# A change to a kernel

A Trainium2 kernel in raw Bass for eight cores. Each change is traced through the code before it is run; then its result is given, and at the end why.

## The inputs

From the reference program:

~~~python
D_MODEL = 1024
BATCH = 8
SEQ = 2048
DEPTH = 1
DEC_BATCH = 128
DEC_SEQ = 8
D_CONV = 512
CONV_WIDTH = 31
HG_HEADS = 4
HG_DK = 128
HG_DV = 128
D_HGRN = HG_HEADS * HG_DK
MEM_HEADS = 4
MEM_HEAD_DIM = 128
D_MEM = MEM_HEADS * MEM_HEAD_DIM
N_MEM = 256
N_BRANCH = 3
D_FF = -(-(8 * D_MODEL) // (3 * 256)) * 256
CHUNK = 32
EPS = 1e-6
D_IN = 2 * D_CONV + 4 * D_HGRN + D_MEM + N_BRANCH * D_MODEL
def setup_inputs(seed: int = 0) -> dict:
    key = jax.random.key(seed)
    ks = iter(jax.random.split(key, 32))
    def nrm(shape, scale):
        return jax.random.normal(next(ks), shape, jnp.float32) * scale
    def gain(shape):
        return 1.0 + nrm(shape, 0.02)
    return {
        'x_prompt': nrm((BATCH, SEQ, D_MODEL), 1.0),
        'x_sample': nrm((DEC_BATCH, DEC_SEQ, D_MODEL), 1.0),
        'mem_prompt': nrm((BATCH, N_MEM, D_MODEL), 1.0),
        'state_conv': nrm((DEPTH, DEC_BATCH, CONV_WIDTH - 1, D_CONV), 0.5),
        'state_hgrn': nrm((DEPTH, DEC_BATCH, HG_HEADS, HG_DK, HG_DV), 0.3),
        'cache_mem_k': nrm((DEPTH, DEC_BATCH, N_MEM, MEM_HEADS, MEM_HEAD_DIM), 1.0),
        'cache_mem_v': nrm((DEPTH, DEC_BATCH, N_MEM, MEM_HEADS, MEM_HEAD_DIM), 1.0),
        'norm_pre_mix': gain((DEPTH, D_MODEL)),
        'norm_post_mix': gain((DEPTH, D_MODEL)),
        'norm_pre_ffn': gain((DEPTH, D_MODEL)),
        'norm_post_ffn': gain((DEPTH, D_MODEL)),
        'w_in': nrm((DEPTH, D_MODEL, D_IN), D_MODEL ** -0.5),
        'conv_w': nrm((DEPTH, CONV_WIDTH, D_CONV), CONV_WIDTH ** -0.5),
        'conv_b': nrm((DEPTH, D_CONV), 0.02),
        'conv_ln_g': gain((DEPTH, D_CONV)),
        'conv_ln_b': nrm((DEPTH, D_CONV), 0.02),
        'w_conv_out': nrm((DEPTH, D_CONV, D_MODEL), D_CONV ** -0.5),
        'hg_lb_logits': nrm((DEPTH + 1, D_HGRN), 0.5),
        'hg_norm_g': gain((DEPTH, HG_DV)),
        'w_hg_out': nrm((DEPTH, D_HGRN, D_MODEL), D_HGRN ** -0.5),
        'mem_norm_g': gain((DEPTH, D_MODEL)),
        'w_mem_kv': nrm((DEPTH, D_MODEL, 2 * D_MEM), D_MODEL ** -0.5),
        'w_mem_out': nrm((DEPTH, D_MEM, D_MODEL), D_MEM ** -0.5),
        'w_out': nrm((DEPTH, D_MODEL, D_MODEL), D_MODEL ** -0.5),
        'w_ffn_gate': nrm((DEPTH, D_MODEL, D_FF), D_MODEL ** -0.5),
        'w_ffn_up': nrm((DEPTH, D_MODEL, D_FF), D_MODEL ** -0.5),
        'w_ffn_down': nrm((DEPTH, D_FF, D_MODEL), D_FF ** -0.5),
    }
~~~

## The kernel

This version passes the check below. Parts that the changes do not touch are left out, as marked.

~~~python
from contextlib import ExitStack
import numpy as np
import ml_dtypes
import concourse.bass as bass
import concourse.mybir as mybir
from concourse.bass_utils import run_bass_kernel_spmd
F32 = mybir.dt.float32
BF16 = mybir.dt.bfloat16
AF = mybir.ActivationFunctionType
ALU = mybir.AluOpType
AX = mybir.AxisListType
EPS = 1e-6
# ... lines 13 to 20 left out
class Count:
    def __init__(self, sem, name, step, known, seen):
        self.sem, self.name, self.step, self.known, self.seen, self.n = sem, name, step, known, seen, 0
    def up(self, *ev):
        self.n += self.step
        self.seen[(self.name,) + ev] = self.n
        return self.sem, self.step
    def at(self, *ev):
        return self.sem, (self.known[(self.name,) + ev] if self.known else self.step)
class Group:
    def __init__(self, gi, name, kind, tiles):
        self.gi, self.name, self.kind, self.tiles = gi, name, kind, tiles
        self.W = 128 * len(tiles)
GROUPS = [Group(g, "p%d" % g, "p", list(range(4 * g, 4 * g + 4))) for g in range(4)] + [Group(4, "s", "s", [16])]
SG = GROUPS[4]
def build_program(known):
    nc = bass.Bass("TRN2", target_bir_lowering=False)
    seen = {}
    def din(name, shape, dt=F32):
        return nc.dram_tensor(name, list(shape), dt, kind="ExternalInput").ap()
    def dout(name, shape, dt=F32):
        return nc.dram_tensor(name, list(shape), dt, kind="ExternalOutput").ap()
    def dint(name, shape, dt=BF16):
        return nc.dram_tensor(name, list(shape), dt, kind="Internal").ap()
# ... lines 45 to 78 left out
    with st:
        def sb(name, shape, dt):
            return st.enter_context(nc.sbuf_tensor(name, list(shape), dt))
        def counter(name, step=1):
            return Count(st.enter_context(nc.semaphore(name)), name, step, known, seen)
        AR = sb("arena", [128, 190 * 512], BF16)
        identb = sb("identb", [128, 128], BF16)
        identf = sb("identf", [128, 128], F32)
        ones32 = sb("ones32", [128, 128], F32)
# ... lines 88 to 107 left out
        def bank(b):
            return Q[b // 2][:, 512 * (b % 2):512 * (b % 2) + 512]
# ... lines 110 to 117 left out
        def obank(G):
            return bank(6 if G.kind == "p" else 0)
# ... lines 120 to 128 left out
        def page(base, G, h):
            return rf((108 + 8 * base) * KB + 2048 * h, 512) if G.kind == "p" else rf((108 + 2 * base) * KB + 512 * h, 128)
# ... lines 131 to 136 left out
        def HG(G, tt):
            return rf(124 * KB + 2048 * tt, 512) if G.kind == "p" else rf(112 * KB, 512)
# ... lines 139 to 142 left out
        def LF(G, n):
            return rf(71.5 * KB + 2048 * n, 512) if G.kind == "p" else Fp(G, n)
        def LK(G, n):
            return rf(79.5 * KB + 2048 * n, 512) if G.kind == "p" else Kp(G, n)
        def ln_mean(G):
            return LK(G, 1) if G.kind == "p" else Pp(G, 0)
        def ln_var(G):
            return LK(G, 2) if G.kind == "p" else Pp(G, 1)
# ... lines 151 to 164 left out
        def omT(G):
            return rb(161 * KB, 4, 512) if G.kind == "p" else rb(162 * KB, 4, 128)
# ... lines 167 to 220 left out
        def h2s(G):
            return rb(156 * KB if G.kind == "p" else 188 * KB, 8, G.W)
# ... lines 223 to 247 left out
        br_out = [counter("br_out%d" % i, 16) for i in range(3)]
# ... lines 249 to 270 left out
        sums_done = counter("sums_done")
# ... lines 272 to 289 left out
        conv_evac = counter("conv_evac")
# ... lines 291 to 302 left out
        dve_step = counter("dve_step")
# ... lines 304 to 323 left out
        pool_step = counter("pool_step")
# ... lines 325 to 328 left out
        csq_ready = counter("csq_ready")
# ... lines 330 to 356 left out
        def tensor_program(pe):
            held = {}
            def take(b):
                if b in held:
                    pe.wait_ge(*held[b])
            def mm(out, pairs, start=True, stop=True):
                ins = None
                n = len(pairs)
                for i, (a, b) in enumerate(pairs):
                    ins = pe.matmul(out, lhsT=a, rhs=b, start=(start and i == 0), stop=(stop and i == n - 1))
                return ins
            def norm_T(n):
                pe.wait_ge(*h_ready.at(n))
                b = hbank(n)
                take(b)
# ... lines 372 to 382 left out
            def memory_kv():
                pe.wait_ge(*wkv_in.at(1, 3))
                pe.wait_ge(*hT_ready.at("m1"))
                for mt in range(2):
                    for e, wv in ((0, wmk), (1, wmv)):
                        b = (4, 5, 6, 3)[2 * mt + e]
                        take(b)
                        mm(bank(b), [(memT[:, k, 128 * mt:128 * mt + 128], wv[:, k, :]) for k in range(8)]).then_inc(*proj_done.up("kv", mt, e))
                        held[b] = mem_ready.at("kv", mt, e)
                for m in range(2):
                    take(4 + m)
                    for h in (2 * m, 2 * m + 1):
                        ins = mm(bank(4 + m)[:, 256 * (h % 2):256 * (h % 2) + 256], [(wmk[:, k, 128 * h:128 * h + 128], memT[:, k, :]) for k in range(8)])
# ... lines 396 to 401 left out
            def next_bank():
                b = ring[turn[0] % 4]
                turn[0] += 1
                take(b)
                return b
            def stage_proj(G):
                hT, Wg = hTv(G), G.W
                pe.wait_ge(*hT_ready.at(G.tiles[-1]))
                def feat(nm, h):
                    return [(W(nm)[:, k, 128 * h:128 * h + 128], hT[:, k, :]) for k in range(8)]
                def tok(nm, tt):
                    return [(hT[:, k, 128 * tt:128 * tt + 128], W(nm)[:, k, :]) for k in range(8)]
                if G.gi == 0:
                    pe.wait_ge(*w1_in["f"].at(3))
                    pe.wait_ge(*w1_in["q"].at(3))
                for h in range(4):
                    b = next_bank()
                    mm(bank(b)[:, 0:Wg], feat("f", h)).then_inc(*proj_done.up(G.name, "f", h))
                    held[b] = act_step.at(G.name, "thf", h)
                    b = next_bank()
                    mm(bank(b)[:, 0:Wg], feat("q", h)).then_inc(*proj_done.up(G.name, "q", h))
                    held[b] = q_ready.at(G.name, h)
                if G.gi == 0:
                    norm_T("m0")
                else:
                    ln_sums(GROUPS[G.gi - 1])
                if G.gi == 0:
                    norm_T("m1")
                    pe.wait_ge(*w1_in["i"].at(3))
                for tt in range(len(G.tiles)):
                    b = next_bank()
                    mm(bank(b), tok("i", tt)).then_inc(*proj_done.up(G.name, "v", tt))
                    held[b] = v_ready.at(G.name, tt)
                if G.gi == 0:
                    pe.wait_ge(*w1_in["ca"].at(3))
                    pe.wait_ge(*w1_in["cb"].at(3))
                for j in range(4):
                    b = next_bank()
                    mm(bank(b)[:, 0:Wg], feat("cb", j)).then_inc(*proj_done.up(G.name, "cb", j))
                    held[b] = th_ready.at(G.name, j)
                    b = next_bank()
                    mm(bank(b)[:, 0:Wg], feat("ca", j)).then_inc(*proj_done.up(G.name, "ca", j))
                    held[b] = u_ready.at(G.name, j)
                if G.gi >= 3:
                    b = next_bank()
                    mm(bank(b), tok("cb", len(G.tiles) - 1)).then_inc(*proj_done.up(G.name, "cb", "ut"))
                    held[b] = th_ready.at(G.name, "ut")
                    b = next_bank()
                    mm(bank(b), tok("ca", len(G.tiles) - 1)).then_inc(*proj_done.up(G.name, "ca", "ut"))
                    held[b] = u_ready.at(G.name, "ut")
                if G.gi == 0:
                    pe.wait_ge(*w1_in["mq"].at(3))
                for h in range(4):
                    b = next_bank()
                    mm(bank(b)[:, 0:Wg], feat("mq", h)).then_inc(*proj_done.up(G.name, "mq", h))
                    held[b] = mq_ready.at(G.name, h)
                if G.gi == 0:
                    memory_kv()
                    pe.wait_ge(*w1_in["hgt"].at(3))
                for tt in range(len(G.tiles)):
                    b = next_bank()
                    mm(bank(b), tok("hgt", tt)).then_inc(*proj_done.up(G.name, "hgt", tt))
                    held[b] = hgt_ready.at(G.name, tt)
            def conv_part(G, J, bs, lo, hi):
                if lo == 0:
                    for c in range(2):
                        pe.wait_ge(*u_ready.at(G.name, 2 * J + c))
                        take(bs[c])
                        if G.gi == 0:
                            pe.wait_ge(*diag_ready.at(2 * J + c))
                for k in range(lo, hi):
                    for i in range(2):
                        for c in range(2):
                            j, rows, cols = 2 * J + c, slice(64 * i, 64 * i + 64), slice(64 * c, 64 * c + 64)
                            if G.kind == "p":
                                ins = pe.matmul(bank(bs[i])[cols, :], lhsT=diag[j][rows, k, :], rhs=UB[rows, j, k:k + 512], start=(k == 0), stop=(k == 30))
                            else:
                                ins = pe.matmul(bank(bs[i])[cols, 0:128].rearrange("p (s t) -> p s t", s=16), lhsT=diag[j][rows, k, :],
                                                rhs=ubs[rows, j, :, k:k + 8], start=(k == 0), stop=(k == 30))
                if hi == 31:
                    ins.then_inc(*conv_done.up(G.name, J))
                    held[bs[0]] = conv_evac.at(G.name, 2 * J)
# ... lines 484 to 495 stand in the diff
                pe.wait_ge(*og_ready.at(G.name, tt))
                take(4)
                pb = bank(4).bitcast(BF16)
                for h in range(4):
                    ins = pe.transpose(pb[:, 128 * h:128 * h + 128], og[:, 128 * h:128 * h + 128], identb[:])
                ins.then_inc(*tr_done.up("og", G.name, tt))
                held[4] = ogT_ready.at(G.name, tt)
            def stage_tiles(G):
                nt = next_tiles(G)
                def att_score(u):
                    tt, e2 = divmod(u, 2)
                    pe.wait_ge(*mq_ready.at(G.name, 3))
                    take(7)
                    for e in range(2):
                        h = 2 * e2 + e
                        ins = pe.matmul(bank(7)[:, 256 * e:256 * e + 256], lhsT=qT(G)[:, h, 128 * tt:128 * tt + 128], rhs=KTp[:, h, :], start=True, stop=True)
                    ins.then_inc(*score_done.up(G.name, "at", u))
                    held[7] = exp_ready.at(G.name, u)
                def att_T(u):
                    pe.wait_ge(*pn_ready.at(G.name, u))
                    take(2)
                    pb = bank(2).bitcast(BF16)
                    for i in range(4):
                        ins = pe.transpose(pb[:, 128 * i:128 * i + 128], pn(u % 2)[:, 128 * i:128 * i + 128], identb[:])
                    ins.then_inc(*tr_done.up("p", G.name, u))
                    held[2] = pT_ready.at(G.name, u)
                def att_av(u):
                    e2 = u % 2
                    pe.wait_ge(*pT_ready.at(G.name, u))
                    take(2)
                    for e in range(2):
                        h = 2 * e2 + e
                        ins = mm(bank(2)[:, 128 * e:128 * e + 128],
                                 [(Vbp[:, mt, 128 * h:128 * h + 128], pT(u % 2)[:, 128 * (2 * e + mt):128 * (2 * e + mt) + 128]) for mt in range(2)])
                    ins.then_inc(*mix_done.up(G.name, u))
                    held[2] = om_ready.at(G.name, u)
                att_score(0)
                for tt in range(4):
                    lo = 128 * tt
                    tap = 16 * (tt % 2)
                    pe.wait_ge(*kw_ready.at(G.name, "k4"))
                    take(3)
                    pb = bank(3).bitcast(BF16)
                    for h in range(4):
                        ins = pe.transpose(pb[:, 128 * h:128 * h + 128], KV[:, 4 * h + tt, 416:544], identb[:])
                    ins.then_inc(*tr_done.up("k", G.name, tt))
                    held[3] = kT_ready.at(G.name, tt)
                    pe.wait_ge(*kw_ready.at(G.name, "all"))
                    pe.wait_ge(*ki_ready.at(G.name, 3))
                    take(4)
                    for h in range(4):
                        for c in range(4):
                            ins = pe.matmul(bank(4)[:, 128 * h + 32 * c:128 * h + 32 * c + 32], lhsT=KV[:, 4 * h + tt, 96 * c:96 * c + 128],
                                            rhs=qdec(G)[:, h, lo + 32 * c:lo + 32 * c + 32], start=True, stop=True)
                    ins.then_inc(*score_done.up(G.name, "hg", tt))
                    held[4] = sm_ready.at(G.name, tt)
                    conv_part(G, tt // 2, (0, 1), tap, tap + 5)
                    pe.wait_ge(*sm_ready.at(G.name, tt))
                    pe.wait_ge(*v_ready.at(G.name, 3))
                    take(6)
                    if G.gi == 0 and tt == 0:
                        pe.wait_ge(*setup_dve.at("Sbf"))
                    else:
                        pe.wait_ge(*S_ready.at(*((G.name, tt - 1) if tt else (GROUPS[G.gi - 1].name, 3))))
                    for h in range(4):
                        o = bank(6)[:, 128 * h:128 * h + 128]
                        ins = mm(o, [(sm[:, 128 * h:128 * h + 128], vb(tt)[:, 128 * h:128 * h + 128]), (qt[:, h, lo:lo + 128], Sbf[:, h, :])])
                    ins.then_inc(*o_done.up(G.name, tt))
                    held[6] = og_ready.at(G.name, tt)
                    pe.wait_ge(*kT_ready.at(G.name, tt))
                    take(5)
                    for h in range(4):
                        ins = mm(bank(5)[:, 128 * h:128 * h + 128], [(kT[:, 128 * h:128 * h + 128], vb(tt)[:, 128 * h:128 * h + 128])])
                    ins.then_inc(*kv_done.up(G.name, tt))
                    held[5] = S_ready.at(G.name, tt)
                    att_T(2 * tt)
                    att_score(2 * tt + 1)
                    conv_part(G, tt // 2, (0, 1), tap + 5, min(tap + 16, 31))
                    att_av(2 * tt)
                    if tt < len(nt):
# ... lines 576 to 581 left out
            def stage_sample(G):
                pe.wait_ge(*conv_evac.at("sconv"))
# ... lines 584 to 586 left out
                take(3)
# ... lines 588 to 593 left out
                take(0)
                for h in range(4):
                    ins = mm(bank(0)[:, 128 * h:128 * h + 128], [(kinvs[:, h, :], qdec(G)[:, h, :])])
# ... lines 597 to 601 left out
                take(4)
                for h in range(4):
                    mm(bank(4)[:, 128 * h:128 * h + 128], [(vb(0)[:, 128 * h:128 * h + 128], sm[:, 128 * h:128 * h + 128])])
                take(5)
                def scores_s(q_):
                    pe.wait_ge(*kt_in[q_ % 2].at(q_))
                    pe.wait_ge(*qm_ready.at(q_, 3))
                    take(6)
                    take(7)
                    for h in range(4):
                        ins = mm(bank(6 + h // 2)[0:32, 256 * (h % 2):256 * (h % 2) + 256],
# ... lines 613 to 616 left out
                def mix_s(q_):
                    bi = q_ % 2
                    pe.wait_ge(*pn_ready.at("s", q_))
                    take(2)
# ... lines 621 to 627 left out
                    if q_ == 0:
                        take(3)
                    for h in range(4):
                        for s_ in range(4):
                            col = 128 * h + 32 * q_ + 8 * s_
                            ins = mm(bank(3)[:, col:col + 8],
# ... lines 634 to 636 left out
                for c in range(16):
# ... lines 638 to 640 left out
                    take(b)
                    pe.wait_ge(*kem_ready.at(c))
                    for h in range(4):
                        ins = mm(bank(b)[:, 128 * h:128 * h + 128], [(kems[q_ % 2][:, h, 128 * cc:128 * cc + 128], vb(0)[:, 128 * h:128 * h + 128])])
# ... lines 645 to 648 left out
                    for h in range(4):
                        ins = mm(bank(5)[:, 128 * h + 8 * c:128 * h + 8 * c + 8], [(S0b[bq % 2][:, bc * 4 + h, :], qdec(G)[:, h, 8 * c:8 * c + 8])])
# ... lines 651 to 657 left out
                take(0)
# ... lines 659 to 666 left out
            for G in GROUPS:
                stage_proj(G)
                if G.kind == "p":
# ... lines 670 to 672 left out
            def w_out_tile(G, tt):
# ... lines 674 to 677 left out
                take(4)
                take(5)
                for hf in range(2):
                    ins = mm(bank(4 + hf), [(mT(G)[:, k, 128 * tt:128 * tt + 128], wo2[:, k, 512 * hf:512 * hf + 512]) for k in range(8)])
# ... lines 682 to 684 left out
            def h2_T(ti):
                pe.wait_ge(*h_ready.at(("x", ti)))
                take(6)
# ... lines 688 to 692 left out
            for G in GROUPS:
                Pv = GROUPS[G.gi - 1] if G.gi else None
                pe.wait_ge(*hT2_in[G.gi % 2].at(G.gi))
                for d in range(8):
                    for br in range(3):
# ... lines 698 to 702 left out
                        take(n % 2)
                        mm(bank(n % 2)[:, 0:G.W], [(wg2(d, br, k), hT2(G)[:, k, :]) for k in range(8)]
                           ).then_inc(*proj_done.up(G.name, "g", n))
                        held[n % 2] = th_ready.at(G.name, "g", n)
                        take(2 + n % 2)
                        mm(bank(2 + n % 2)[:, 0:G.W], [(wbo(d, br, j), br2(G, br)[:, j, :]) for j in range(4)]
# ... lines 709 to 712 left out
                    if Pv and G.kind == "p" and d % 2 == 0 and d >= 2:
                        h2_T(Pv.tiles[d // 2 - 1])
                    if G.kind == "s" and d % 2 and d >= 3:
# ... lines 716 to 720 left out
            def down(G, tt):
                ti = G.tiles[tt]
                for hf in range(2):
                    b = 4 + 2 * (ti % 2) + hf
                    take(b)
# ... lines 726 to 731 left out
            for G in GROUPS:
                pe.wait_ge(*h2T_in[G.gi % 2].at(G.gi))
                for j in range(22):
# ... lines 735 to 738 left out
                    take(b)
                    mm(bank(b)[:, 0:G.W], [(wfg(i)[:, k, po:po + 128], h2T(G)[:, k, :]) for k in range(8)]).then_inc(*proj_done.up(G.name, "fg", j))
                    held[b] = sg_ready.at(G.name, j)
                    take(b + 1)
                    mm(bank(b + 1)[:, 0:G.W], [(wfu(i)[:, k, po:po + 128], h2T(G)[:, k, :]) for k in range(8)]).then_inc(*proj_done.up(G.name, "fu", j))
# ... lines 744 to 750 left out
        def scalar_program(act):
# ... lines 752 to 785 left out
            def ln_silu(G, j):
                act.wait_ge(*ln_ready.at(G.name, j))
                act.activation(out=(cTp if G.kind == "p" else cTs)[:, j, :], in_=LF(G, j), func=AF.Silu, scale=vecT[:, j, 32:33], bias=vecT[:, j, 33:34]
# ... lines 789 to 793 left out
            def stage_proj(G):
                Wg = G.W
                Pv = GROUPS[G.gi - 1] if G.gi else None
                def key_windows(h):
                    if h == 3 and G.kind == "p":
                        act.wait_ge(*qd_ready.at(G.name, 3))
                        if Pv:
                            act.wait_ge(*br_out[1].at(Pv.gi))
                        act.copy(qtall[:, :, 0, :], qdall[:, :, 0, :])
                    act.wait_ge(*kinv_ready.at(G.name, h))
                    if G.kind == "p":
# ... lines 805 to 836 left out
                if G.gi >= 3:
                    act.wait_ge(*proj_done.at(G.name, "cb", "ut"))
                    act.wait_ge(*u_ready.at(G.name, 2))
                    if G.kind == "s":
# ... lines 841 to 843 left out
                for h in range(4):
                    act.wait_ge(*proj_done.at(G.name, "mq", h))
                    if Pv and h == 0:
                        act.wait_ge(*br_out[2].at(Pv.gi))
# ... lines 848 to 860 left out
                for tt in range(len(G.tiles)):
                    act.wait_ge(*proj_done.at(G.name, "hgt", tt))
                    act.wait_ge(*qd_ready.at(G.name, tt if G.kind == "p" else 3))
                    act.activation(out=HG(G, tt), in_=next_bank(), func=AF.Silu).then_inc(*hgt_ready.up(G.name, tt))
            def conv_out_(G, j, b):
                act.wait_ge(*conv_done.at(G.name, j // 2))
                if G.kind == "p":
                    act.activation(out=LF(G, j), in_=bank(b), func=AF.Identity, scale=0.5, bias=vecT[:, j, 31:32]).then_inc(*conv_evac.up(G.name, j))
                else:
                    act.activation(out=LF(G, j), in_=bank(b)[:, 0:G.W], func=AF.Identity, scale=0.5, bias=vecT[:, j, 31:32])
                    act.activation(out=LK(G, j), in_=bank(b)[:, 0:G.W], func=AF.Square, scale=0.5, bias=vecT[:, j, 31:32]).then_inc(*conv_evac.up(G.name, j))
            def o_squares(G, tt):
                if G.kind == "p":
# ... lines 874 to 937 left out
            def stage_sample(G):
                act.wait_ge(*sconv_in.at(0))
                act.activation(out=ubs[:, :, :, 0:30], in_=sconvf.rearrange("p j (s r) -> p j s r", s=16), func=AF.Copy, scale=2.0
                               ).then_inc(*conv_evac.up("sconv"))
# ... lines 942 to 990 left out
            for G in GROUPS:
                stage_proj(G)
                if G.kind == "p":
# ... lines 994 to 1013 left out
            for G in GROUPS:
                Pv = GROUPS[G.gi - 1] if G.gi else None
                for d in range(8):
# ... lines 1017 to 1024 left out
                    if G.kind == "s":
# ... lines 1026 to 1067 left out
        def vector_program(dve):
            def own(*ev):
                return dve_step.up(*ev)
# ... lines 1071 to 1075 left out
            dve.memset(ones32[:], 1.0).then_inc(*setup_dve.up("ones"))
# ... lines 1077 to 1088 left out
            dve.tensor_tensor(ident64, identf[:, 0:64], identf[:, 64:128], op=ALU.add).then_inc(*setup_dve.up("id64"))
# ... lines 1090 to 1094 left out
            dve.tensor_scalar(lbt[:, 1, :], lbt[:, 0, :], 0.25, 0.75, op0=ALU.mult, op1=ALU.add).then_inc(*setup_dve.up("a"))
            dve.tensor_scalar(lbt[:, 2, :], lbt[:, 0, :], -0.25, 0.25, op0=ALU.mult, op1=ALU.add).then_inc(*setup_dve.up("b"))
            dve.tensor_scalar(lbt[:, 3, :], lbt[:, 0, :], 0.25, -0.25, op0=ALU.mult, op1=ALU.add).then_inc(*setup_dve.up("nb"))
# ... lines 1098 to 1110 left out
            def ln_center(G):
                mean, var = ln_mean(G), ln_var(G)
                dve.wait_ge(*sums_done.at(G.name))
# ... lines 1114 to 1118 left out
                for j in range(4):
                    dve.tensor_tensor(LF(G, j), LF(G, j), mean, op=ALU.subtract).then_inc(*own(G.name, "cen", j))
# ... lines 1121 to 1123 left out
            def ln_scale(G):
                var = ln_var(G)
                dve.wait_ge(*dve_step.at(G.name, "rln"))
                for j in range(4):
                    dve.tensor_tensor(LF(G, j), LF(G, j), var, op=ALU.mult).then_inc(*ln_ready.up(G.name, j))
            def stage_proj(G):
# ... lines 1130 to 1132 left out
                CH = 32 if G.kind == "p" else 8
                s0 = startp[:] if G.kind == "p" else startss
# ... lines 1135 to 1146 left out
                def gated(j):
# ... lines 1148 to 1151 left out
                    if G.kind == "p":
                        dve.scalar_tensor_tensor(UB[:, j, 30:542], thp(j % 2), 1.0, ca, op0=ALU.add, op1=ALU.mult).then_inc(*u_ready.up(G.name, j))
                    else:
                        dve.scalar_tensor_tensor(ubs[:, j, :, 30:38], thp(j % 2)[:, 0:128].rearrange("p (s t) -> p s t", s=16), 1.0,
                                                 ca.rearrange("p (s t) -> p s t", s=16), op0=ALU.add, op1=ALU.mult).then_inc(*u_ready.up(G.name, j))
                def windows_a():
# ... lines 1158 to 1160 left out
                    if G.gi:
                        dve.wait_ge(*br_out[1].at(G.gi - 1))
# ... lines 1163 to 1180 left out
                if Pv:
                    dve.wait_ge(*conv_done.at(Pv.name, 1))
                    if G.kind == "p":
# ... lines 1184 to 1206 left out
                if G.kind == "p":
# ... lines 1208 to 1211 left out
                if G.gi >= 3:
# ... lines 1213 to 1216 left out
                    dve.scalar_tensor_tensor(thp(0), thp(0), 1.0, ca, op0=ALU.add, op1=ALU.mult).then_inc(*u_ready.up(G.name, "ut"))
# ... lines 1218 to 1232 left out
            def stage_tiles(G):
# ... lines 1234 to 1251 left out
                for tt in range(4):
# ... lines 1253 to 1264 left out
                    for h in range(4):
                        ins = dve.scalar_tensor_tensor(S32[:, h, :], S32[:, h, :], dtile[:, h, tt:tt + 1], bank(5)[:, 128 * h:128 * h + 128], op0=ALU.mult, op1=ALU.add)
# ... lines 1267 to 1272 left out
            def stage_sample(G):
# ... lines 1274 to 1302 left out
                for q_ in range(4):
                    masked_q(q_)
                    for c in range(4 * q_, 4 * q_ + 4):
# ... lines 1306 to 1308 left out
                        dve.tensor_tensor(sv, sv, bank(c % 2).rearrange("p (h v) -> p h v", h=4), op=ALU.add).then_inc(*S_ready.up("s", c))
# ... lines 1310 to 1317 left out
                dve.tensor_tensor(oTs.rearrange("p h t -> p (h t)"), oTs.rearrange("p h t -> p (h t)"), bank(5), op=ALU.add).then_inc(*oT_ready.up("s"))
                probs(3)
                o_gate(G, 0)
            for G in GROUPS:
                stage_proj(G)
                if G.kind == "p":
# ... lines 1324 to 1326 left out
            def post(ti):
# ... lines 1328 to 1331 left out
                dve.tensor_tensor(x2[ti % 2], x2[ti % 2], tmp2, op=ALU.add).then_inc(*res_ready.up(("x", ti)))
# ... lines 1333 to 1339 left out
            for G in GROUPS:
                Pv = GROUPS[G.gi - 1] if G.gi else None
                for d in range(8):
                    A = acc2(d % 2)[:, 0:G.W]
                    for br in range(3):
# ... lines 1345 to 1349 left out
                        dve.scalar_tensor_tensor(A if br == 0 else t_, t_, 1.0, pr, op0=ALU.add, op1=ALU.mult).then_inc(*own(G.name, "gp", n))
                        if br == 1:
                            dve.wait_ge(*dve_step.at(G.name, "gp", n))
                            dve.tensor_tensor(A, A, t_, op=ALU.add).then_inc(*mg_ready.up(G.name, d, 1))
                        elif br == 2:
# ... lines 1355 to 1358 left out
                            dve.tensor_tensor(mT(G)[:, d, :], A, t_, op=ALU.add).then_inc(*mg_ready.up(G.name, d, 2))
                    if G.kind == "s":
# ... lines 1361 to 1372 left out
            def ffn_post(ti):
# ... lines 1374 to 1379 left out
                dve.tensor_tensor(x3[ti % 2], x3[ti % 2], tmp3, op=ALU.add).then_inc(*res_ready.up(("F", ti)))
# ... lines 1381 to 1387 left out
                    dve.wait_ge(*sg_ready.at(G.name, j))
                    dve.wait_ge(*proj_done.at(G.name, "fu", j))
                    if j == 14 and G.gi == 0:
                        dve.wait_ge(*h2_out.at(3))
                    if j == 0 and G.gi:
                        dve.wait_ge(*down_done.at(GROUPS[G.gi - 1].tiles[-1]))
                    dve.tensor_tensor(act3(j)[:, 0:G.W], sg3(j % 2)[:, 0:G.W], bank(2 * (j % 2) + 1)[:, 0:G.W], op=ALU.mult).then_inc(*act_ready.up(G.name, j))
                for ti in G.tiles[:-1]:
                    ffn_post(ti)
                late = G.tiles[-1]
            ffn_post(late)
        def gpsimd_program(pool):
            def root(n, scale, eps):
                a, b = nst(nst_of[n])
                pool.wait_ge(*ss_ready.at(n))
                pool.tensor_scalar(a, a, scale, eps, op0=ALU.mult, op1=ALU.add).then_inc(*pool_step.up(n, "var"))
                pool.wait_ge(*pool_step.at(n, "var"))
                pool.tensor_tensor(b, a, powc[:, 0:1], op=ALU.pow).then_inc(*rstd_ready.up(n))
            late = [("mix", c) for c in range(0, O_FGU, 4096)]
            caches = [("cache", 2 * n + e) for n in range(4) for e in range(2)]
            ffn = [("ffn", c) for c in range(O_FGU, N_LATE, 4096)]
            pieces = late + caches + ffn
            def to_bf16(n):
                for _ in range(min(n, len(pieces))):
                    nm, k = pieces.pop(0)
                    if nm == "cache":
                        dst, src = (b_v[:, 8 * (k // 2):8 * (k // 2) + 8, :], cvL[:, 8 * (k // 2):8 * (k // 2) + 8, :]) if k % 2 else (
                            b_kt[:, 16 * (k // 2):16 * (k // 2) + 16, :], ckT[:, 16 * (k // 2):16 * (k // 2) + 16, :])
                    else:
                        c1 = min(k + 4096, N_LATE)
                        dst, src = b_late[:, k:c1], w_late[:, k:c1]
                    pool.dma_start(out=dst, in_=src).then_inc(*bf_done[nm].up(k))
            pool.memset(powc[:, 0:1], -0.5).then_inc(*setup_pool.up("half"))
            pool.memset(powc[:, 1:2], EPS).then_inc(*setup_pool.up("one"))
            pool.wait_ge(*x_in[1].at(1))
            def weights(dst, src, landed, *ev):
                for k in range(0, 8, 2):
                    pool.dma_start(out=dst[:, k:k + 2, :], in_=src[:, k:k + 2, :]).then_inc(*landed.up(*ev, k // 2))
            pool.wait_ge(*setup_pool.at("one"))
            weights(W("f"), w1["f"], w1_in["f"])
            root(0, 1.0 / 1024, EPS)
            root(1, 1.0 / 1024, EPS)
            weights(W("q"), w1["q"], w1_in["q"])
            root(2, 1.0 / 1024, EPS)
            root(3, 1.0 / 1024, EPS)
            weights(W("i"), w1["i"], w1_in["i"])
            root("m0", 1.0 / 1024, EPS)
            weights(W("cb"), w1["cb"], w1_in["cb"])
            root("m1", 1.0 / 1024, EPS)
            weights(W("ca"), w1["ca"], w1_in["ca"])
            weights(W("mq"), w1["mq"], w1_in["mq"])
            weights(wmk, wkv[0], wkv_in, 0)
            weights(wmv, wkv[1], wkv_in, 1)
            weights(W("hgt"), w1["hgt"], w1_in["hgt"])
            pool.wait_ge(*consts_in.at("all"))
            def stage_proj(G):
                for h in range(4):
                    pool.wait_ge(*dve_step.at(G.name, "rP", h))
                    pool.tensor_tensor(Kp(G, h), Kp(G, h), Fp(G, h), op=ALU.mult).then_inc(*kinv_ready.up(G.name, h))
                if G.kind == "p":
                    D = decs[:].rearrange("p h (t c) -> p (h t) c", c=4)
                    pool.wait_ge(*dve_step.at(G.name, "dec", 3))
                    pool.tensor_copy(dpre[:, :, 0], D[:, :, 0])
                    pool.tensor_tensor(dpre[:, :, 1], D[:, :, 0], D[:, :, 1], op=ALU.mult).then_inc(*pool_step.up(G.name, "d1"))
                    pool.tensor_copy(dsuf[:, :, 2], D[:, :, 3])
                    pool.tensor_tensor(dsuf[:, :, 1], D[:, :, 2], D[:, :, 3], op=ALU.mult).then_inc(*pool_step.up(G.name, "d2"))
                    pool.wait_ge(*pool_step.at(G.name, "d1"))
                    pool.tensor_tensor(dpre[:, :, 2], dpre[:, :, 1], D[:, :, 2], op=ALU.mult).then_inc(*pool_step.up(G.name, "d3"))
                    pool.wait_ge(*pool_step.at(G.name, "d2"))
                    pool.tensor_tensor(dsuf[:, :, 0], D[:, :, 1], dsuf[:, :, 1], op=ALU.mult)
                    pool.wait_ge(*pool_step.at(G.name, "d3"))
                    pool.tensor_tensor(dtile[:].rearrange("p h t -> p (h t)"), dpre[:, :, 2], D[:, :, 3], op=ALU.mult).then_inc(*dtab_ready.up(G.name))
                to_bf16(1)
                for tt in range(len(G.tiles)):
                    pool.wait_ge(*hgt_ready.at(G.name, tt))
                    v = HG(G, tt).rearrange("p (h d) -> p h d", h=4)
                    pool.tensor_tensor(v, v, hgb[:].unsqueeze(1).to_broadcast([128, 4, 128]), op=ALU.mult).then_inc(*hgg_ready.up(G.name, tt))
            def o_root(G, tt):
                pool.wait_ge(*osq_ready.at(G.name, tt))
                pool.tensor_scalar(osq, osq, 1.0 / 128, EPS, op0=ALU.mult, op1=ALU.add).then_inc(*pool_step.up(G.name, "o", tt))
# ... lines 1468 to 1486 stand in the diff
                    nt = next_tiles(G)
                    for tt in range(4):
                        if tt < len(nt):
                            root(nt[tt], 1.0 / 1024, EPS)
                        o_root(G, tt)
                        if tt % 2:
                            squares(G, tt // 2)
                        to_bf16(2 if tt % 2 else 1)
                else:
                    for bq in range(8):
                        pool.wait_ge(*s0b_ready.at(bq))
                        sv = S0f[bq].rearrange("p (s h) v -> p s h v", s=2)
                        dv = decs[:, :, 2 * bq:2 * bq + 2].rearrange("p h s -> p s h").unsqueeze(3).to_broadcast([128, 2, 4, 128])
                        pool.tensor_tensor(sv, sv, dv, op=ALU.mult).then_inc(*sd_ready.up(bq))
                    o_root(G, 0)
            for ti in range(17):
                root(("w", ti), 1.0 / 1024, 4 * EPS)
                to_bf16(1)
                root(("x", ti), 1.0 / 1024, EPS)
            for ti in range(17):
                root(("F", ti), 1.0 / 1024, EPS)
        def sync_program(sp):
            def gain(dst, row):
                sp.dma_start(out=dst, in_=gains[row:row + 1, :].partition_broadcast(128)).then_inc(*gain_in.up(row))
                sp.wait_ge(*gain_in.at(row))
            def x_load(n):
                i = x_slot[n]
                if n in (4, 5):
                    sp.wait_ge(*h_ready.at(n - 4))
                elif n not in (0, 1, 2, 3, "m0", "m1"):
                    sp.wait_ge(*h_ready.at(n - 2))
                src = mem[128 * (i - 4):128 * (i - 4) + 128, :] if n in ("m0", "m1") else x_all[128 * n:128 * n + 128, :]
                sp.dma_start(out=xt(i), in_=src).then_inc(*x_in[i].up(n))
            x_load(0)
            for i, (dst, src) in enumerate([(identb[:], c_identb), (identf[:], c_identf)]):
                sp.dma_start(out=dst, in_=src).then_inc(*ident_in.up(i))
            sp.dma_start(out=gA[:], in_=gains[0:1, :].partition_broadcast(128)).then_inc(*gain_in.up(0))
            sp.dma_start(out=vec36f[0:36, :], in_=vec36).then_inc(*vec_in.up(0))
            for n in (1, 2, 3, "m0", "m1"):
                x_load(n)
            cs = [(causp[:], c_causp), (causs[:], c_causs), (crows[:], c_crows), (seqm[:], c_seqm), (hgb[:], hgn.partition_broadcast(128))]
            for i, (dst, src) in enumerate(cs):
                sp.dma_start(out=dst, in_=src).then_inc(*consts_in.up("all" if i == len(cs) - 1 else i))
            sp.wait_ge(*gain_in.at(0))
            gain(gMem, 4)
            x_load(4)
            x_load(5)
            def store_hT(G):
                sp.wait_ge(*hT_ready.at(G.tiles[-1]))
                sp.dma_start(out=hT_d[G.gi, :, :, 0:G.W], in_=hTv(G)).then_inc(*hT_out.up(G.gi))
            def store_br(b, G, src):
                sp.dma_start(out=br_d[b, G.gi, :, :, 0:G.W], in_=src).then_inc(*br_out[b].up(G.gi))
            store_hT(GROUPS[0])
            for mt in range(2):
                for e, dst in ((0, o_mk), (1, o_mv)):
                    sp.wait_ge(*mem_ready.at("kv", mt, e))
                    sp.dma_start(out=dst[128 * mt:128 * mt + 128, :], in_=kvp(2 * mt + e)).then_inc(*kv_out.up("all" if mt and e else (mt, e)))
            sp.dma_start(out=o_ncs[:, 0:22, :], in_=sconv[:, 8:30, :]).then_inc(*sconv_out.up(0))
            for G in GROUPS[:4]:
                if G.gi:
                    Pv = GROUPS[G.gi - 1]
                    sp.wait_ge(*cT_ready.at(Pv.name, 3))
                    store_br(0, Pv, cTp)
                if G.gi == 3:
                    sp.wait_ge(*dve_step.at(G.name, "ut"))
                    sp.dma_start(out=o_ncp, in_=thp(0)[98:128, :]).then_inc(*conv_out.up("p"))
                    sp.wait_ge(*conv_out.at("p"))
                for ti in (4 * G.gi + 6, 4 * G.gi + 7, 4 * G.gi + 8, 4 * G.gi + 9):
                    if ti < 17:
                        x_load(ti)
                store_hT(GROUPS[G.gi + 1])
                sp.wait_ge(*ogT_ready.at(G.name, 3))
                store_br(1, G, ogT(G))
                sp.wait_ge(*om_ready.at(G.name, 7))
                store_br(2, G, omT(G))
            sp.wait_ge(*h_ready.at(16))
            sp.dma_start(out=sconvf, in_=sconvT).then_inc(*sconv_in.up(0))
            def state_in(b):
                sp.dma_start(out=S0f[b], in_=shg[:, 8 * b:8 * b + 8, :]).then_inc(*s0f_in[b].up(b))
            def state_store(b):
# ... lines 1567 to 1574 left out
            sp.wait_ge(*sums_done.at("p3"))
# ... lines 1576 to 1584 left out
            sp.wait_ge(*br_out[0].at(3))
# ... lines 1586 to 1618 left out
            def load2(G):
# ... lines 1620 to 1623 left out
                for b in range(3):
                    sp.wait_ge(*br_out[b].at(G.gi))
                    sp.dma_start(out=br2(G, b), in_=br_d[b, G.gi, :, :, 0:G.W]).then_inc(*br2_in[G.gi % 2].up(G.gi, b))
            sp.wait_ge(*conv_evac.at("sconv"))
# ... lines 1628 to 1672 left out
            for G in GROUPS[1:]:
                Pv = GROUPS[G.gi - 1]
                for ti in Pv.tiles:
# ... lines 1676 to 1686 left out
                    elif G.kind == "s":
# ... lines 1688 to 1801 left out
    return tuple(np.ascontiguousarray(a, np.float32) for a in (yp, ys, ncp, nhp, mk, mv, ncs, nhs))
~~~

## The check

Each version is built for the chip and then run in the instruction-level simulator with its race detector on. The run must end, and the outputs must be finite and agree with the reference within bounds. A version can fail by a data race, a semaphore race, a deadlock, NaN or inf, wrong values, a read of memory that it has not written, or a refusal by the build. The simulator fills memory that was never written with NaN and refuses most reads of bytes that still belong to an earlier tile. The race detector takes semaphore waits and drains, with what follows from them, as order. Queue order serves between TensorE's matmuls and transposes, except in the row-tile case below; on another engine it does not order a compute instruction's write after an earlier compute instruction's read, whatever the distance. It also counts as data races, when nothing orders them, two engines on one PSUM bank and 32-partition quadrant, reads included; two matmuls from different row tiles of one tiling mode into one bank and quadrant; and two Pool instructions in which different Q7 cores both read or both write the same 16 partitions, the cores being counted from each operand's start partition. A wait on an engine's compute instruction covers its earlier compute instructions. Most reads of SBUF or PSUM bytes last written under another tensor's name are refused, padding included.

## Change 1, to the kernel above

~~~diff
--- before.py
+++ after.py
@@ -484,12 +484,12 @@
                     held[bs[1]] = conv_evac.at(G.name, 2 * J + 1)
             def ln_sums(G):
                 pe.wait_ge(*conv_evac.at(G.name, 3))
-                take(4)
-                mm(bank(4)[:, 0:G.W], [(ones32[:], LF(G, j)) for j in range(4)])
-                take(5)
                 if G.kind == "p":
                     pe.wait_ge(*csq_ready.at(G.name))
-                mm(bank(5)[:, 0:G.W], [(ones32[:], LK(G, j)) for j in range(3 if G.kind == "p" else 4)]).then_inc(*sums_done.up(G.name))
+                take(4)
+                mm(bank(4)[:, 0:G.W], [(ones32[:], v) for v in ([LK(G, 1)] if G.kind == "p" else [LF(G, j) for j in range(4)])])
+                take(5)
+                mm(bank(5)[:, 0:G.W], [(ones32[:], v) for v in ([LK(G, 0)] if G.kind == "p" else [LK(G, j) for j in range(4)])]).then_inc(*sums_done.up(G.name))
                 held[4] = dve_step.at(G.name, "var")
                 held[5] = dve_step.at(G.name, "var")
             def og_T(G, tt):
@@ -1468,19 +1468,28 @@
                 pool.wait_ge(*pool_step.at(G.name, "o", tt))
                 pool.tensor_tensor(ors, osq, powc[:, 0:1].to_broadcast([128, 4]), op=ALU.pow).then_inc(*rstd_ready.up("o", G.name, tt))
             def squares(G, J):
-                if J == 0 and G.gi:
-                    pool.wait_ge(*br_out[0].at(G.gi - 1))
-                for c in range(2):
-                    pool.wait_ge(*conv_evac.at(G.name, 2 * J + c))
-                    ins = pool.tensor_tensor(LK(G, J + c), LF(G, 2 * J + c), LF(G, 2 * J + c), op=ALU.mult)
-                    if J == 0:
-                        ins.then_inc(*pool_step.up(G.name, "sq", c))
+                def step(ins, *ev):
+                    ins.then_inc(*pool_step.up(G.name, *ev))
                 if J == 0:
+                    if G.gi:
+                        pool.wait_ge(*br_out[0].at(G.gi - 1))
+                    for c in range(2):
+                        pool.wait_ge(*conv_evac.at(G.name, c))
+                        step(pool.tensor_tensor(LK(G, c), LF(G, c), LF(G, c), op=ALU.mult), "sq", c)
                     pool.wait_ge(*pool_step.at(G.name, "sq", 1))
-                    pool.tensor_tensor(LK(G, 0), LK(G, 0), LK(G, 1), op=ALU.add).then_inc(*pool_step.up(G.name, "sq", 2))
-                    pool.wait_ge(*pool_step.at(G.name, "sq", 2))
+                    step(pool.tensor_tensor(LK(G, 0), LK(G, 0), LK(G, 1), op=ALU.add), "ss", 1)
+                    pool.wait_ge(*pool_step.at(G.name, "ss", 1))
+                    step(pool.tensor_tensor(LK(G, 1), LF(G, 0), LF(G, 1), op=ALU.add), "sum", 1)
                 else:
-                    ins.then_inc(*csq_ready.up(G.name))
+                    for c in (2, 3):
+                        pool.wait_ge(*conv_evac.at(G.name, c))
+                        step(pool.tensor_tensor(LK(G, 2), LF(G, c), LF(G, c), op=ALU.mult), "sq", c)
+                        pool.wait_ge(*pool_step.at(G.name, "sq", c))
+                        step(pool.tensor_tensor(LK(G, 0), LK(G, 0), LK(G, 2), op=ALU.add), "ss", c)
+                        pool.wait_ge(*pool_step.at(G.name, "ss", c))
+                    step(pool.tensor_tensor(LK(G, 2), LF(G, 2), LF(G, 3), op=ALU.add), "sum", 2)
+                    pool.wait_ge(*pool_step.at(G.name, "sum", 2))
+                    pool.tensor_tensor(LK(G, 1), LK(G, 1), LK(G, 2), op=ALU.add).then_inc(*csq_ready.up(G.name))
             for G in GROUPS:
                 stage_proj(G)
                 if G.kind == "p":
~~~

### Trace

1. The diff, in order.
 - `ln_sums` on TensorE: the `csq_ready` wait moves ahead of `take(4)`. For a prompt group, bank 4 now gets one matmul over `LK(G, 1)` and bank 5 one over `LK(G, 0)`. The sample branch keeps four `LF` and four `LK` operands. `sums_done` stays on the last matmul.
 - `squares`, J == 0, on Pool: squares of `LF` 0 and 1 go into `LK` 0 and 1, their sum into `LK` 0, then `LF` 0 + `LF` 1 into `LK` 1. The `pool_step` events are "sq" 0, "sq" 1, "ss" 1, "sum" 1.
 - `squares`, J == 1, on Pool: for c = 2 and 3 a square goes into `LK` 2 and is added to `LK` 0. Then `LF` 2 + `LF` 3 goes into `LK` 2, and `LK` 1 + `LK` 2 into `LK` 1, which raises `csq_ready`.

2. Arithmetic. After J = 0, `LK` 0 = L0² + L1² and `LK` 1 = L0 + L1. In J = 1, c = 2 gives `LK` 0 = L0² + L1² + L2², and c = 3 adds L3². Then `LK` 2 = L2 + L3 and `LK` 1 becomes L0 + L1 + L2 + L3. On TensorE, `ones32` times `LK` 1 sums over 128 partitions, so bank 4 holds the sum over all 512 channels, as the four `LF` matmuls did. Bank 5 holds the sum of squares from `LK` 0. The indices are not swapped: bank 4 was the mean bank and gets the plain sum. Only fp32 rounding order changes.

3. Are the Pool instructions ordered among themselves? The Trainium skill's GPSIMD page says consecutive Pool instructions are no barrier between Q7 cores, and the check gives no queue order for a write after a read, so every pair needs a wait.
 - "ss" 1 reads both squares: `pool_step.at(G.name, "sq", 1)` covers "sq" 0 as the earlier increment.
 - "sum" 1 overwrites `LK` 1, which "sq" 1 wrote and "ss" 1 read: the wait on "ss" 1 closes it.
 - "sq" 2 writes `LK` 2, which nothing in J = 0 of this group touched.
 - "ss" 2 reads `LK` 2 after the wait on "sq" 2, and `LK` 0 after the wait on "ss" 1.
 - "sq" 3 overwrites `LK` 2, which "ss" 2 read: the loop body ends with a wait on "ss" 2.
 - "ss" 3 waits on "sq" 3; its `LK` 0 was covered by the "ss" 2 wait.
 - "sum" 2 overwrites `LK` 2 after the wait on "ss" 3.
 - The final add reads `LK` 1 from "sum" 1 and `LK` 2 from "sum" 2; "sum" 2 has the larger count, so its wait covers both.
 Every operand starts at the tile's own first partition over 128 partitions, so each core stays on its own 16.

4. Could the counter be met by other increments? `pool_step` is raised only by Pool in the printed lines, in program order. Between J = 0 and J = 1 stand `root` and `o_root` for tiles 2 and 3, whose "var" and "o" counts are recorded in the same order. The events "ss" and "sum" are new keys, raised before they are waited on, and none repeats within a group: "sq" has 0 to 3, "ss" 1 to 3, "sum" 1 and 2. Each group now makes nine steps instead of three, small for a step of 1. The old meaning of "sq" 2 was the add of J = 0; the only printed wait on it is removed with it.

5. Who writes `LF` before the new reads? `conv_out_` on ScalarE writes `LF(G, j)` and raises `conv_evac.up(G.name, j)`. "sum" 1 reads `LF` 0 and 1 after waits on c = 0 and 1; "sum" 2 reads 2 and 3 after c = 2 and 3. Later, `ln_center` on VectorE overwrites `LF` in place. It starts with `sums_done`, which TensorE raises after waiting on `csq_ready`, carried by the last Pool instruction. So even the latest Pool read of `LF` precedes that write.

6. `LK` 1 and 2 become `ln_mean` and `ln_var` for prompt groups. Does VectorE write them while someone still reads?
 - TensorE reads `LK` 1 in the bank 4 matmul, which now carries more weight because that buffer is the mean. `sums_done` is on the bank 5 matmul issued after it. The Trainium skill's tensor-engine page says matmuls complete in program order, and the check says a wait covers earlier instructions. `ln_center` waits on it first.
 - Pool's last read of `LK` 2 is the `csq_ready` instruction itself, ahead of the same chain.

7. The next group's first Pool write of `LK`: for G = p1, J == 0 waits `br_out[0].at(0)`. That store waits `cT_ready` of p0 j = 3, which comes from ScalarE's `ln_silu`, which waits `ln_ready`, raised by `ln_scale` after reading `var`. All four `ln_scale` multiplies and the earlier centring with `mean` are done by then. "sq" 2 on `LK` 2 comes later still on Pool and rests on the same wait. The wait is now nested as `if G.gi:` under J == 0, so p0 skips it as before, and p3 waits on p2's store. The middle trips behave alike.

8. Does the earlier `csq_ready` wait close a cycle? TensorE calls `ln_sums(p0)` inside `stage_proj(p1)`, after the eight f and q projections. The wait was already there, one matmul group later, and that skipped group raised no semaphore. Pool needs `conv_evac` of p0 (TensorE's convolution was issued in `stage_tiles(p0)`), and the `o_root` inputs, whose o matmuls are also issued earlier. For p1, `br_out[0].at(0)` needs `ln_sums(p0)`, issued well before the tiles of p1. No dependence points forward.

9. Banks 4 and 5. `take(4)` and `take(5)` still stand directly before their matmuls, so the last readers recorded in `held` are waited on. `held[4]` and `held[5]` stay on "var", after `sums_done`. A single pair in `mm` has start and stop both true, so it overwrites. Operands are fp32 views of 512 columns, one bank, as before. Pool reads and writes SBUF only, with fp32 multiply and add already in use there.

10. Sample group: `LF` and `LK` comprehensions give the same four pairs each, and `squares` is called only in the branch with `squares(G, tt // 2)`, the prompt one. Nothing there changes.

11. Forecast. The riskiest new access is the repeated reuse of `LK(G, 2)` on Pool, written three times, and it is closed by `pool.wait_ge(*pool_step.at(G.name, "ss", c))`. The reads of `LK` 1 ahead of the mean write are closed by `sums_done`. Lines 1114 to 1118 are left out, but they start after that wait. No fault was met, so the version should pass.

Verdict before the run: it passes the check (chance of passing: 94 in 100).

### Result

The version passed the check. It also gave the right result on a Trainium2 chip.

## Why change 1 passed

A near version failed with a data race:

~~~text
RaceCondition: Single-core race (core 0)
WRITE(arena) without proper synchronization with prior op WRITE(arena) which is DVE instruction #136, but this WRITE is only synchronized with DVE instructions through #126.
Prior Instruction I-11862 : DVE TensorCopy out=[dt.bfloat16@arena_set+44544:[[97280, 128], [608, 4], [1, 30]]] in=[dt.bfloat16@arena_set+45056:[[97280, 128], [608, 4], [1, 30]]]  update:S[dve_step]++1
Current Instruction I-14041 :  PL TensorTensor out=[dt.float32@arena_set+21888:[[48640, 128], [1, 512]]] in=[dt.float32@arena_set+19840:[[48640, 128], [1, 512]], dt.float32@arena_set+19840:[[48640, 128], [1, 512]]] op=AluOpType.mult  update:S[pool_step]++1
~~~

From that version to this one:

~~~diff
--- before.py
+++ after.py
@@ -1469,17 +1469,26 @@
                 pool.tensor_tensor(ors, osq, powc[:, 0:1].to_broadcast([128, 4]), op=ALU.pow).then_inc(*rstd_ready.up("o", G.name, tt))
             def squares(G, J):
-                if J == 0 and G.gi:
-                    pool.wait_ge(*br_out[0].at(G.gi - 1))
-                for c in range(2):
-                    pool.wait_ge(*conv_evac.at(G.name, 2 * J + c))
-                    pool.tensor_tensor(LK(G, 2 * J + c), LF(G, 2 * J + c), LF(G, 2 * J + c), op=ALU.mult).then_inc(*pool_step.up(G.name, "sq", 2 * J + c))
-                pool.wait_ge(*pool_step.at(G.name, "sq", 2 * J + 1))
-                pool.tensor_tensor(LK(G, 2 * J), LK(G, 2 * J), LK(G, 2 * J + 1), op=ALU.add).then_inc(*pool_step.up(G.name, "sum", 2 * J))
-                pool.wait_ge(*pool_step.at(G.name, "sum", 2 * J))
-                pool.tensor_tensor(LK(G, 2 * J + 1), LF(G, 2 * J), LF(G, 2 * J + 1), op=ALU.add).then_inc(*pool_step.up(G.name, "sum", 2 * J + 1))
-                if J:
-                    pool.tensor_tensor(LK(G, 0), LK(G, 0), LK(G, 2), op=ALU.add)
-                    pool.wait_ge(*pool_step.at(G.name, "sum", 3))
-                    pool.tensor_tensor(LK(G, 1), LK(G, 1), LK(G, 3), op=ALU.add).then_inc(*csq_ready.up(G.name))
+                def step(ins, *ev):
+                    ins.then_inc(*pool_step.up(G.name, *ev))
+                if J == 0:
+                    if G.gi:
+                        pool.wait_ge(*br_out[0].at(G.gi - 1))
+                    for c in range(2):
+                        pool.wait_ge(*conv_evac.at(G.name, c))
+                        step(pool.tensor_tensor(LK(G, c), LF(G, c), LF(G, c), op=ALU.mult), "sq", c)
+                    pool.wait_ge(*pool_step.at(G.name, "sq", 1))
+                    step(pool.tensor_tensor(LK(G, 0), LK(G, 0), LK(G, 1), op=ALU.add), "ss", 1)
+                    pool.wait_ge(*pool_step.at(G.name, "ss", 1))
+                    step(pool.tensor_tensor(LK(G, 1), LF(G, 0), LF(G, 1), op=ALU.add), "sum", 1)
+                else:
+                    for c in (2, 3):
+                        pool.wait_ge(*conv_evac.at(G.name, c))
+                        step(pool.tensor_tensor(LK(G, 2), LF(G, c), LF(G, c), op=ALU.mult), "sq", c)
+                        pool.wait_ge(*pool_step.at(G.name, "sq", c))
+                        step(pool.tensor_tensor(LK(G, 0), LK(G, 0), LK(G, 2), op=ALU.add), "ss", c)
+                        pool.wait_ge(*pool_step.at(G.name, "ss", c))
+                    step(pool.tensor_tensor(LK(G, 2), LF(G, 2), LF(G, 3), op=ALU.add), "sum", 2)
+                    pool.wait_ge(*pool_step.at(G.name, "sum", 2))
+                    pool.tensor_tensor(LK(G, 1), LK(G, 1), LK(G, 2), op=ALU.add).then_inc(*csq_ready.up(G.name))
             for G in GROUPS:
                 stage_proj(G)
~~~

The easiest place to break was where the second pair's scratch lives, because it must fit in arena bytes nothing else uses without a wait between. `LK(G, n)` for a prompt group is `rf(79.5 * KB + 2048 * n, 512)`, so pages 0 to 2 span 79.5 KB to 85.5 KB. The parent kernel used only those three, and this version still does: `pool.tensor_tensor(LK(G, 2), LF(G, c), LF(G, c), op=ALU.mult)` serves both c = 2 and c = 3, and `pool.wait_ge(*pool_step.at(G.name, "ss", c))` guards each rewrite.

The near version wrote `LK(G, 2 * J + c)`, reaching page 3. The message's Pool output, float32 offset 21888, is byte 87552, or 85.5 KB, exactly `LK(G, 3)`; its input 19840 is 77.5 KB, `LF(G, 3)`. That page runs to 87.5 KB. The DVE copy writes from bf16 offset 44544, 87 KB, so its first row of 30 elements, 60 bytes, falls inside the page's last 512 bytes, with Pool synchronized only through DVE #126; its next row starts 1216 bytes on, past the page. The copy's four rows of 30, read 512 elements on, are likely the `UB` halo; its placement line is not printed.

The rule, from the message, is that two engines' writes to the same arena bytes need a wait. The remaining same-engine hazards are closed by the "sq", "ss" and "sum" waits, which the check asks for because it takes waits and drains, with what follows from them, and not Pool's queue order, as order.

The trace in hindsight. The forecast was right. Step 3 decided it: it followed every Pool pair on pages 0 to 2 to a wait, and step 11 named the reuse of `LK(G, 2)` as riskiest. The trace never computed where the pages lie in the arena, nor said that a fourth page would run into other data, so the near version's danger was not seen. Steps 6, 7 and 11 rest partly on left-out lines: the ones that write mean and var, and the one that raises `cT_ready`. The pass settles those orders in the simulator, and the chip run gave the right result.

To carry over. When a change adds scratch pages to a hand-laid arena, compute each page's byte range against its neighbours, and when it reuses one page instead, check that a wait separates every read on Pool from the next write.
